# A change to a kernel

A Trainium2 kernel in raw Bass. Each change is traced through the code before it is run; then its result is given, and at the end why.

## The inputs

From the reference program:

~~~python
D_MODEL = 2048
BATCH = 1
SEQ = 256
DEPTH = 2
GDN_HEADS = 16
GDN_HEAD_DIM = 128
GDN_WIDTH = GDN_HEADS * GDN_HEAD_DIM
GDN_CHUNK = 64
CONV_K = 4
CONV_CH = 3 * GDN_WIDTH
SWA_Q_HEADS = 32
SWA_KV_HEADS = 4
SWA_HEAD_DIM = 64
SWA_GROUP = SWA_Q_HEADS // SWA_KV_HEADS
SWA_WIDTH = SWA_Q_HEADS * SWA_HEAD_DIM
SWA_KV_WIDTH = SWA_KV_HEADS * SWA_HEAD_DIM
WINDOW = 128
SWA_BLOCK = 128
ROPE_THETA = 10000.0
NORM_EPS = 1e-6
L2_EPS = 1e-6
SPLIT_SIZES = (CONV_CH, GDN_HEADS, GDN_HEADS, GDN_WIDTH,
               SWA_WIDTH, SWA_KV_WIDTH, SWA_KV_WIDTH, SWA_WIDTH,
               D_MODEL, D_MODEL)
IN_COLS = CONV_CH + 2 * GDN_HEADS + GDN_WIDTH + 2 * SWA_WIDTH + 2 * SWA_KV_WIDTH + 2 * D_MODEL
DEPTH_2 = 1
GRID_W = 64
D_ATTN = D_MODEL // 2
HEAD_DIM = 128
N_ATTN_HEADS = D_ATTN // HEAD_DIM
WIN_R = 8
WIN_C = 16
D_REC = D_MODEL - D_ATTN
REC_BLOCKS = 8
REC_BLOCK_W = D_REC // REC_BLOCKS
CONV_W = 4
C_RG = 8.0
D_IN_PROJ = 3 * D_ATTN + 2 * D_REC
D_PLE = 256
def setup_inputs(seed=0):
    out = dict(first_inputs(seed))
    for name, value in second_inputs(seed + 1).items():
        if name != "x":
            out[name + "_2"] = value
    return out
def setup_inputs(seed=0):
    import zlib
    import numpy as np
    out = dict(_drawn_inputs(seed))
    spreads = {}
    factors = {'norm_w': 3.577,
     'gdn_norm_w': 4.21,
     'swa_sinks': 8.0,
     'g_mix_pre_2': 2.748,
     'rpb_2': 8.0,
     'b_rg_a_2': 60.222,
     'b_rg_i_2': 30.931,
     'g_attn_out_2': 17.029,
     'g_rec_out_2': 16.956,
     'g_mix_post_2': 3.901,
     'g_ffn_pre_2': 3.738,
     'g_ffn_post_2': 18.267,
     'g_ple_pre_2': 32.152,
     'g_ple_post_2': 25.147,
     'conv_b_2': 4.267}
    for name, (base, spread) in spreads.items():
        noise = np.random.default_rng([zlib.crc32(name.encode()), seed]).standard_normal(out[name].shape)
        drawn = base * np.exp(spread * noise) if base else spread * noise
        out[name] = __import__('jax').numpy.asarray(drawn.astype(out[name].dtype))
    for name, factor in factors.items():
        out[name] = (out[name] * factor).astype(out[name].dtype)
    return out
~~~

## The kernel

This version passes the check below. Parts that the changes do not touch are left out, as marked.

~~~python
from contextlib import ExitStack
import numpy as np
import concourse.bass as bass
from concourse import mybir
F32 = mybir.dt.float32
F32R = mybir.dt.float32r
I32 = mybir.dt.int32
ALU = mybir.AluOpType
ACT = mybir.ActivationFunctionType
AX = mybir.AxisListType
P = 128
D = 2048
KT = D // P
T = 256
LAYERS = 2
HEADS = 16
PAIRS = HEADS // 2
KV = 4
DFF = 5632
FF_GROUPS = DFF // P // 4
# ... lines 21 to 24 left out
Q_PRE, Q_GDN, Q_END, Q_SWA, Q_OUT = 2, 2 * PAIRS, 8, 2 * KV, 4
Q_LAYER = Q_PRE + Q_GDN + Q_END + Q_SWA + Q_END + Q_OUT
Q_NA, Q_RG, Q_MIX, Q_FF, Q_PLE = 6, 4, 4, 3 * FF_GROUPS, 4
Q_SECOND = LAYERS * Q_LAYER
N_Q = Q_SECOND + Q_NA + Q_RG + Q_MIX + Q_FF + Q_PLE
CONST_AT, CONST_N = {}, 0
# ... lines 31 to 36 left out
PAR_AT, PAR_N = {}, 0
# ... lines 38 to 41 left out
SEC_AT, SEC_N = {}, 0
# ... lines 43 to 47 left out
class Steps:
# ... lines 49 to 54 left out
    def start(self, who):
        self.seen[who] = []
        if who == "act":
            self.seen["dma"] = []
    def done(self, inst, who, step):
        seen = self.seen.setdefault(who, [])
        assert step not in seen, (self.stage, who, step)
        seen.append(step)
        known = self.places.setdefault(who, [])
        if step not in known:
            known.append(step)
        assert known.index(step) == len(seen) - 1, (self.stage, who, step)
        inst.then_inc(self.sems[who], 16 if who == "dma" else 1)
    def wait_runs(self, eng, who, runs):
        assert who in self.seeded, (self.stage, who)
        eng.wait_ge(self.sems[who], runs * len(self.places.get(who, [])) + 1)
    def seed(self, eng, who):
        if who in self.seeded:
            eng.sem_inc(self.sems[who], 1)
    def wait(self, eng, who, step, run=0):
        known = self.places.get(who, [])
        at = known.index(step) + 1 if step in known else 1
        unit = 16 if who == "dma" else 1
        eng.wait_ge(self.sems[who], (run * len(known) + at) * unit + (1 if who in self.seeded else 0))
def build_program(nc, places, x_t, c_t, pos, stream, ada, ple_w, ple_x, rg_w, rpb, consts, params, params2, out_t, until=None):
    ctx = ExitStack()
    with ctx:
        def sb(name, shape, dt=F32):
            return ctx.enter_context(nc.sbuf_tensor(name, shape, dt))
        def sem(name):
# ... lines 85 to 94 stand in the diff
        C = sb("C", [P, CONST_N])
        PAR = sb("PAR", [P, LAYERS, PAR_N])
        SEC = sb("SEC", [P, SEC_N])
        WS = sb("WS", [P, 7168])
        KR = sb("KR", [P, KV, T])
        VB = sb("VB", [P, 2, KV * 64])
        ROPE = sb("ROPE", [P, 2, T])
        CA = sb("CA", [P, KT])
        MOD = sb("MOD", [P, 48])
# ... lines 104 to 107 left out
        PB = [ctx.enter_context(nc.psum_tensor(f"bank{i}", [P, 512], F32)) for i in range(8)]
        G = PB[0:2]
# ... lines 110 to 112 left out
        def const(name, a=0, b=None):
            at, n = CONST_AT[name]
            return C[:, at + a:at + (n if b is None else b)]
        def par(l, name, a=0, n=None):
            at, m = PAR_AT[name]
            return PAR[:, l, bass.ds(at + a, m if n is None else n)]
        def sec(name, a=0, n=None):
            at, m = SEC_AT[name]
            return SEC[:, bass.ds(at + a, m if n is None else n)]
        def ws(at, *shape, of=WS):
            n = int(np.prod(shape))
            v = of[:, at:at + n]
            if len(shape) == 2:
                v = v.rearrange("p (a b) -> p a b", b=shape[1])
            if len(shape) == 3:
                v = v.rearrange("p (a b c) -> p a b c", b=shape[1], c=shape[2])
            return v
# ... lines 130 to 134 left out
        lo_ready = sem("lo_ready")
        half_used = sem("half_used")
        tile_ready = sem("tile_ready")
        tile_taken = sem("tile_taken")
        const_in = sem("const_in")
        mod_ready = sem("mod_ready")
# ... lines 141 to 151 left out
        st_norm = stage("norm")
# ... lines 153 to 162 left out
        st_out = stage("out", seeded=("dve",))
        st_post, st_na, st_rgset, st_rg = stage("post"), stage("na", seeded=("pool",)), stage("rgset"), stage("rg", seeded=("pe", "dve"))
        st_gu, st_dn, st_zero, st_ple, st_gate = stage("gu", seeded=("dve",)), stage("dn", seeded=("dve",)), stage("zero"), stage("ple"), stage("gate", seeded=("dve",))
# ... lines 166 to 187 left out
        def pe_half(pe, q, sbk, k, fill, bank, xh, xl, token_major=False, between=None, tiles=None):
            out = G[bank]
            pe.wait_ge(lo_ready, q * 8 + (2 * sbk + k + 1))
            if k == 0:
                pe.wait_ge(tile_taken, fill + 1)
            s = (2 * sbk + k) % 4
            for j in range(KT // 2):
                if j == KT // 4 and between:
                    between()
                kt = k * (KT // 2) + j
                if tiles and kt % 4 == 0:
                    tiles(kt // 4)
                wh, wl = Wh[:, s, j * P:(j + 1) * P], Wl[:, s, j * P:(j + 1) * P]
                first, last = kt == 0, kt == KT - 1
                if token_major:
                    for tt in range(2):
                        o = out[:, tt * P:(tt + 1) * P]
                        ah, al = xh[:, kt, tt * P:(tt + 1) * P], xl[:, kt, tt * P:(tt + 1) * P]
                        pe.matmul(o, ah, wh, start=first and tt == 0, stop=False, skip_group_check=True)
                        pe.matmul(o, ah, wl, start=False, stop=False, skip_group_check=True)
                        mm = pe.matmul(o, al, wh, start=False, stop=last, skip_group_check=True)
                else:
                    pe.matmul(out[:, 0:T], wh, xh[:, kt, :], start=first, stop=False)
# ... lines 211 to 216 stand in the diff
            act.wait_ge(half_used, q * 8 + (n - 3))
            act.copy(Wh[:, n % 4, :], raw[:, (sbk + 2) % 4, k * (D // 2):(k + 1) * (D // 2)]).then_inc(hi_ready, 1)
        def dve_low(dve, q, sbk, k):
            n = 2 * sbk + 4 + k
            dve.wait_ge(hi_ready, q * 8 + n + 1)
            dve.tensor_tensor(Wl[:, n % 4, :], raw[:, (sbk + 2) % 4, k * (D // 2):(k + 1) * (D // 2)],
                              Wh[:, n % 4, :].bitcast(F32), ALU.subtract).then_inc(lo_ready, 1)
        def act_tile(act, q, sbk):
            act.wait_ge(half_used, q * 8 + (2 * sbk + 2))
        block = ctx.enter_context(nc.Block())
        @block.sync
        def _(sp):
# ... lines 229 to 232 left out
            sp.dma_start(Y[:, 0:1, :].bitcast(I32), pos).then_inc(const_in, 16)
            sp.dma_start(X[:], x_t).then_inc(x_in, 16)
            for s in range(4):
                sp.dma_start(raw[:, s, :], stream[s]).then_inc(landed[s], 16)
            with sp.Fori(1, N_Q if until is None else until) as q:
                for s in range(4):
                    sp.wait_ge(lo_ready, q * 8 + (2 * s - 6))
                    sp.dma_start(raw[:, s, :], stream[q * 4 + s]).then_inc(landed[s], 16)
            sp.wait_ge(x_final, 1)
            sp.dma_start(out_t, X[:]).then_inc(out_done, 16)
            sp.wait_ge(out_done, 16)
        def act_norm(act, run, src, wcol, bcol, split=False):
# ... lines 245 to 261 left out
        def dve_norm(dve, run, src, split=False):
# ... lines 263 to 273 left out
        def pe_norm(pe, run, split=False, whole=True):
# ... lines 275 to 296 left out
        def dve_setup(dve):
# ... lines 298 to 307 left out
            last, at = "turns", 0
            for n, part in enumerate(TWO_PI_PARTS):
                S.wait(dve, "dve", last)
                S.done(dve.scalar_tensor_tensor(rx[:, 2 + n % 2, :], rx[:, 1, :], -part, rx[:, at, :], ALU.mult, ALU.add), "dve", f"less{n}")
                last, at = f"less{n}", 2 + n % 2
# ... lines 313 to 335 left out
        def dve_ada(dve, l):
# ... lines 337 to 353 left out
            dve.scalar_tensor_tensor(NW[:], MOD[:, 16:32], 1.0, par(l, "norm_w"), ALU.add, ALU.mult).then_inc(mod_ready, 1)
# ... lines 355 to 365 left out
        def act_gate_slabs(act, l, j):
            for x in range(2):
                act.wait_ge(gm_used, l * GM + (j * 2 + (x + 2)))
                act.dma_start(gm_slab[x], ada[l, bass.ds(j * (2 * P) + x * P, P), 2 * D:3 * D]).then_inc(gm_in[x], 16)
        def dve_gate_slabs(dve, l, j):
            for x in range(2):
                dve.wait_ge(gm_in[x], (l * (KT // 2) + (j + 1)) * 16)
                dve.wait_ge(gm_used, l * GM + (j * 2 + (x + 3)))
                dve.scalar_tensor_tensor(gm_acc, gm_slab[x], CA[:, bass.ds(j * 2 + x, 1)], gm_acc, ALU.mult, ALU.add).then_inc(gm_used, 1)
# ... lines 375 to 380 left out
        def dve_gate(dve, l):
# ... lines 382 to 385 left out
            dve.tensor_scalar(MOD[:, 32:48], MOD[:, 32:48], 0.5, None, ALU.mult).then_inc(mod_ready, 1)
# ... lines 387 to 389 left out
        def pe_pre(pe, l):
            S = st_pre
            S.start("pe")
            for b in range(8):
                for k in range(2):
                    if b in (4, 5):
                        pe_half(pe, l * Q_LAYER + b // 4, b % 4, k, l * 184 + b, b % 2, Hh, Hl, token_major=True)
                    else:
                        pe_half(pe, l * Q_LAYER + b // 4, b % 4, k, l * 184 + b, b % 2, Hh, Hl,
                                tiles=normed(pe, l) if b == 0 else None)
                if b == 5:
                    for i in range(2):
                        pe.wait_ge(tile_taken, l * 184 + (2 * i + 4))
# ... lines 403 to 408 left out
        def act_pre(act, l):
            S = st_pre
            S.start("act")
            q = l * Q_LAYER
            for b in range(8):
                act_cast(act, q + b // 4, b % 4, 0)
# ... lines 415 to 420 stand in the diff
                    act.copy(VB[:, :, (b - 4) * P:(b - 3) * P], src[:, 0:T].rearrange("p (t c) -> p t c", t=2)).then_inc(tile_taken, 1)
                elif b == 6:
                    act.activation(ba[:, 0, :], src[0:HEADS, 0:T], ACT.Identity, scale=-1.0, bias=const("zero")[0:HEADS]).then_inc(tile_taken, 1)
                else:
                    act.activation(ba[:, 1, :], src[0:HEADS, 0:T], ACT.Identity, bias=par(l, "dt")[0:HEADS]).then_inc(tile_taken, 1)
            act.wait_ge(tile_taken, l * 184 + 8 + 2)
# ... lines 427 to 441 left out
        def dve_pre(dve, l):
# ... lines 443 to 445 left out
            st_norm.wait(dve, "dve", "lo3", l)
            S.done(dve.memset(cin[:, :, 0:3], 0.0), "dve", "zero")
            for b in range(8):
                dve_low(dve, q + b // 4, b % 4, 0)
                dve_low(dve, q + b // 4, b % 4, 1)
                if b == 5:
                    dve.wait_ge(tile_taken, l * 184 + 6)
# ... lines 453 to 472 left out
        LEVEL, SCAN = 5, 10
# ... lines 474 to 574 left out
        def act_gdn(act, l, i, gemm, chain):
# ... lines 576 to 580 left out
            def work(n):
                if n == 0:
                    st_cv.wait(act, "dve", "conv3_3", r)
                    S.done(act.activation(tmp[:, 0:4, :], cs[:, 0:4, :], ACT.Tanh, scale=0.5), "act", "tanh")
                    S.wait_runs(act, "dve", r)
                    S.done(act.dma_start(gb[:], rows_d[:, bass.ds(c * 2, 2), :].partition_broadcast(P)), "dma", "gb")
                    S.done(act.activation(zs, zin, ACT.Tanh, scale=0.5), "act", "tanh_z")
                    S.wait(act, "dve", "silu", r)
                    S.done(act.activation(tmp[:, 0:4, :], cs[:, 0:4, :], ACT.Square), "act", "sq")
                if n == 3:
                    S.wait(act, "pe", "ssq", r)
                    for h in range(2):
                        S.done(act.activation(tmp[:, 2 * h:2 * h + 2, :], B[h][:, :].rearrange("p (a b) -> p a b", b=T), ACT.Ln, bias=const("eps4")), "act", f"ln{h}")
                    for h in range(2):
                        S.wait(act, "act", f"ln{h}", r)
                        S.done(act.activation(tmp[:, 2 * h:2 * h + 2, :], tmp[:, 2 * h:2 * h + 2, :], ACT.Exp, scale=-0.5,
                                              bias=const("zero" if h else "lnq")), "act", f"rs{h}")
                if n == 3:
                    S.wait(act, "pool", "E2", r)
                    S.done(act.activation(E[:, :, :], E[:, :, :], ACT.Exp, scale=-1.0), "act", "decay")
                    S.wait(act, "dve", "conv5_3", r)
                    S.done(act.activation(tmp[:, 4:6, :], cs[:, 4:6, :], ACT.Tanh, scale=0.5), "act", "tanh_v")
                    S.done(act.activation(cdec, gb[:, 0, :, 63::64], ACT.Exp), "act", "cdec")
                    S.wait(act, "act", "cdec", r)
                    S.done(act.activation(gb[:, 0], gb[:, 0], ACT.Exp), "act", "exp_gc")
                if n == SCAN:
                    S.wait(act, "pe", "U", r)
                    S.done(act.copy(U[:], u4(B[0][:, :])), "act", "U")
                if n == SCAN + 4:
                    S.wait(act, "pe", "o3", r)
                    S.done(act.activation(osq, B[5][:, :].rearrange("p (a b) -> p a b", b=T), ACT.Square), "act", "osq")
                    S.done(act.copy(ot, B[5][:, :].rearrange("p (a b) -> p a b", b=T)), "act", "ot")
                if n == SCAN + 5:
                    S.wait(act, "pe", "ossq", r)
                    S.done(act.activation(osq, B[4][:, :].rearrange("p (a b) -> p a b", b=T), ACT.Ln, scale=1.0 / P, bias=const("eps")), "act", "o_ln")
                    S.wait(act, "act", "o_ln", r)
                    S.done(act.activation(osq, osq, ACT.Exp, scale=-0.5, bias=const("zero")), "act", "o_rs")
            for n in range(16):
                if chain:
                    work(n)
                if gemm:
                    b, k = n // 2, n % 2
                    act_cast(act, q + b // 4, b % 4, k)
                    if k:
# ... lines 625 to 629 left out
                        dst = zin[:, b, :] if b < 2 else cin[:, b - 2, 3:3 + T]
# ... lines 631 to 654 left out
        def dve_gdn(dve, l, i, gemm, chain):
# ... lines 656 to 670 left out
            def before(n):
# ... lines 672 to 681 left out
                if LEVEL <= n < LEVEL + 5:
                    s = 2 << (n - LEVEL)
                    at = 64 * (n - LEVEL)
# ... lines 685 to 703 left out
            def after(n):
# ... lines 705 to 725 left out
                if LEVEL <= n < LEVEL + 5:
# ... lines 727 to 729 left out
                    if n < LEVEL + 4:
                        S.wait(dve, "pe", f"MZ{s}", r)
                        mm = upper(Mm, s)
# ... lines 733 to 753 left out
            def next_conv(n):
                if n == SCAN + 3:
                    st_cv.start("dve")
                if n == SCAN + 4:
                    if chain:
                        S.wait(dve, "pe", "o3", r)
                    dve.wait_ge(tile_taken, l * 184 + 8 + i * 8 + 6 + 2)
# ... lines 761 to 773 left out
            if gemm and chain:
                dve_low(dve, q + 1, 3, 1)
# ... lines 776 to 782 stand in the diff
                if half == 0:
                    st_gdn.wait(pe, "dve", "o_lo", l * PAIRS + PAIRS - 1)
                else:
# ... lines 786 to 796 stand in the diff
                S.start("act")
                if half == 0:
                    act_gate_slabs(act, l, j)
                r, q = l * Q_END + j, l * Q_LAYER + q0 + j
                S.wait_runs(act, "dve", r)
# ... lines 802 to 812 stand in the diff
            with dve.Fori(0, Q_END) as j:
                S.start("dve")
                r, q = l * Q_END + j, l * Q_LAYER + q0 + j
# ... lines 816 to 828 stand in the diff
        Pm = [ws(4096, 2, 384), ws(4864, 2, 384)]
        qsin = ws(4096, 4, T)
# ... lines 831 to 835 left out
        def pe_swa(pe, l, g, gemm, chain):
# ... lines 837 to 841 left out
            def before(n):
                if n == 0:
                    pe.wait_ge(tile_taken, l * 184 + 104 + c * 8 + 8 + 2)
# ... lines 845 to 883 left out
        def act_swa(act, l, g, gemm, chain):
# ... lines 885 to 889 left out
            def work(n):
                t = n // 4
                if n == 0:
                    S.done(act.activation(zsb, zx, ACT.Tanh, scale=0.5), "act", "tanh_z")
                    S.done(act.copy(kg, KR[:, bass.ds(c, 1), :].rearrange("p a b -> p (a b)")), "act", "kg")
                    S.done(act.copy(vg, VB[:, :, bass.ds(c * 64, 64)]), "act", "vg")
                if n % 4 == 2 and n < 16:
                    S.wait(act, "dve", f"negm{t}", r)
                    for h in range(2):
                        for x, (a, b) in enumerate(((0, 128), (128, 384))):
                            m = 2 * h + x
                            S.done(act.activation(Pm[t % 2][:, h, a:b], Pm[t % 2][:, h, a:b], ACT.Exp, scale=0.125,
                                                  bias=negm[:, m:m + 1], accum_out=den[:, m:m + 1]), "act", f"exp{t}_{m}")
                    S.done(act.activation(esink, esink, ACT.Exp), "act", f"esink{t}")
                if n % 4 == 0 and n:
                    t = n // 4 - 1
                    S.wait(act, "pe", f"turn{t}", r)
                    for h in range(2):
                        x = act.copy(PT[:, h, :], B[2 + h][:, 0:384])
                    S.done(x, "act", f"PT{t}")
                if n % 4 == 2 and n > 2:
                    t = n // 4 - 1
                    S.wait(act, "dve", f"o{t}", r)
                    S.done(act.copy(Oh[:, bass.ds(c * 4 + t, 1), :].rearrange("p a b -> p (a b)"), of), "act", f"hi{t}")
            for n in range(16):
                if chain:
                    work(n)
                if gemm:
                    b, k = n // 2, n % 2
                    act_cast(act, q + b // 4, b % 4, k)
                    if k:
# ... lines 921 to 926 stand in the diff
                act.wait_ge(tile_taken, l * 184 + 104 + g * 8 + 8 + 2)
            if chain:
                work(16)
                work(18)
        def dve_swa(dve, l, g, gemm, chain):
            S, q = st_swa, l * Q_LAYER + Q_PRE + Q_GDN + Q_END + 2 * g
# ... lines 933 to 936 left out
            def before(n):
                t = n // 4
                if n == 0:
                    dve.wait_ge(tile_taken, l * 184 + 104 + c * 8 + 8 + 2)
# ... lines 941 to 975 left out
                if n % 4 == 2 and n > 2:
# ... lines 977 to 983 left out
                    at = bass.ds(c * 4 + t, 1)
# ... lines 985 to 995 left out
        def act_out(act, l):
# ... lines 997 to 999 left out
            S_end.wait(act, "dve", "y", l * Q_END + Q_END - 1)
# ... lines 1001 to 1015 stand in the diff
            for g in range(4):
                S.wait(dve, "act", f"hi{g}", l)
                S.done(dve.tensor_tensor(Hl[:, 4 * g:4 * g + 4, :], Y[:, 4 * g:4 * g + 4, :],
                                         Hh[:, 4 * g:4 * g + 4, :].bitcast(F32), ALU.subtract), "dve", f"lo{g}")
# ... lines 1020 to 1032 stand in the diff
            with pe.Fori(0, Q_OUT) as j:
# ... lines 1034 to 1040 stand in the diff
            for g in range(4):
                S.wait(pe, "act", f"sq{g}", run)
                for j in range(4 * g, 4 * g + 4):
                    i = pe.matmul(B[0][:, 0:T], ones, sq_of[:, j, :], start=j == 0, stop=j == KT - 1)
            S.done(i, "pe", "sum")
        def act_post(act, run, src):
# ... lines 1047 to 1076 left out
        Q2, F2 = Q_SECOND, LAYERS * 184
        def pe_na(pe, i):
            S = st_na
            S.start("pe")
            for h in range(5):
                x = (h - 1) % 2
                if h:
                    pe.wait_ge(tile_taken, i * 12 + (F2 + 3 * h + 2))
# ... lines 1085 to 1105 left out
        def act_na(act, i):
            S = st_na
            S.start("act")
            for h in range(5):
                x = (h - 1) % 2
                for n in range(6):
# ... lines 1112 to 1129 left out
                    if h < 4:
# ... lines 1131 to 1133 left out
                        if k:
                            if h >= 2 and n == 1:
                                S.wait(act, "pe", f"score{h - 2}", i)
                            if h >= 2 and n == 5:
# ... lines 1138 to 1143 stand in the diff
                                act.copy((qh, kh)[n // 2][h % 2], src).then_inc(tile_taken, 1)
        def pool_na(pool, i):
# ... lines 1146 to 1191 left out
        def dve_rgset(dve):
# ... lines 1193 to 1200 left out
            at = SEC_AT["b_a"][0]
# ... lines 1202 to 1222 left out
        def act_rg(act, i, gemm, chain):
# ... lines 1224 to 1227 left out
            for b in range(4):
# ... lines 1229 to 1255 left out
                if gemm:
# ... lines 1257 to 1259 left out
                    dst = yin[:, b // 2, :] if b % 2 else xin[:, b // 2, 2:2 + T]
                    act.copy(dst, G[b % 2][:, 0:T]).then_inc(tile_taken, 1)
        def dve_rg(dve, i, gemm, chain):
# ... lines 1263 to 1266 left out
            for b in range(4):
                if chain and b == 0:
                    S.wait_runs(dve, "dve", r)
                    dve.wait_ge(tile_taken, r * 4 + (F_R + 4 + 2))
# ... lines 1271 to 1298 left out
                if chain and b == 3:
# ... lines 1300 to 1307 left out
                        S.done(dve.tensor_tensor_scan(hh[:, 2 * m + 1, ::-1], aa[:, 2 * m + 1, ::-1], gi_t[:, 2 * m + 1, ::-1], 0.0, ALU.mult, ALU.add), "dve", f"bwd{m}")
                    S.wait(dve, "dve", "bwd1", r)
# ... lines 1310 to 1333 stand in the diff
        Q_F, F_F = Q_M + Q_MIX, F_M + 16
        Q_P, F_P = Q_F + Q_FF, F_F + 16 * FF_GROUPS
        fg, ft, fu = ws(0, 4, T), ws(1024, 4, T), ws(2048, 4, T)
        fd = [ws(3072, 2, T), ws(3584, 2, T)]
        fo = ws(4096, 4, T)
# ... lines 1339 to 1345 stand in the diff
            S.start("act")
            S.wait_runs(act, "dve", run)
# ... lines 1348 to 1360 stand in the diff
            S.done(act.copy(Oh[:, 4 * par_:4 * par_ + 4, :], fo), "act", "hi")
        def dve_gu(dve, q, f, run):
            st_gu.start("dve")
# ... lines 1364 to 1372 stand in the diff
            S.wait(dve, "act", "hi", run)
            S.done(dve.tensor_tensor(Ol[:, 4 * par_:4 * par_ + 4, :], fo, Oh[:, 4 * par_:4 * par_ + 4, :].bitcast(F32), ALU.subtract), "dve", "lo")
        def pe_dn(pe, q, f, run, par_, hidden):
            st_gu.wait(pe, "dve", "lo", run)
            for b in range(4):
                for k in range(2):
                    pe.wait_ge(lo_ready, q * 8 + (2 * b + k + 1))
                    pe.wait_ge(tile_taken, f + (2 * b + k + 1))
                    s = (2 * b + k) % 4
                    for t in range(2):
                        for x in range(4):
                            at = (t * 4 + x) * P
                            o = G[k][:, t * T:(t + 1) * T]
                            wh, wl = Wh[:, s, at:at + P], Wl[:, s, at:at + P]
# ... lines 1387 to 1390 left out
                    m.then_inc(half_used, 1)
        def act_dn(act, q, f, run, par_, hidden):
            S = st_dn
            S.start("act")
            for b in range(4):
                for k in range(2):
                    act_cast(act, q, b, k)
                    h = 2 * b + k
                    if h < 2:
                        S.wait_runs(act, "dve", run)
# ... lines 1401 to 1406 stand in the diff
        def dve_dn(dve, q, f, run, par_, hidden):
            S = st_dn
            S.start("dve")
            for b in range(4):
                for k in range(2):
                    dve_low(dve, q, b, k)
                    h = 2 * b + k
                    dve.wait_ge(tile_taken, f + (h + 1 + 2))
# ... lines 1415 to 1429 left out
        plw, px, pg = ws(0, KT, 2 * P), ws(4096, 2, T), ws(4608, 4, T)
# ... lines 1431 to 1440 left out
        def act_ple(act):
            S = st_ple
            S.start("act")
            st_norm.wait(act, "pe", "sum", 5)
            S.done(act.dma_start(plw, ple_w), "dma", "ple_w")
            S.done(act.dma_start(px, ple_x), "dma", "ple_x")
# ... lines 1447 to 1456 stand in the diff
            with pe.Fori(0, 2) as i:
                pe_na(pe, i)
            pe_rg(pe, 0, True, False)
            with pe.Fori(1, Q_RG) as i:
# ... lines 1461 to 1474 stand in the diff
            act_post(act, 0, X)
            st_post.wait(act, "dve", "x3", 0)
            act_norm(act, 2, X, sec("mix_pre"), None)
            with act.Fori(0, 2) as i:
# ... lines 1479 to 1482 left out
            with act.Fori(1, Q_RG) as i:
                act_rg(act, i, True, True)
            act_rg(act, Q_RG, False, True)
# ... lines 1486 to 1496 stand in the diff
            act_norm(act, 4, X, sec("ffn_pre"), None)
            st_norm.wait(act, "dve", "lo3", 4)
            feed_forward(act, act_gu, act_hidden, act_dn)
            st_dn.wait(act, "dve", "y7", FF_GROUPS - 1)
            act_post(act, 2, Y)
            st_post.wait(act, "dve", "x3", 2)
# ... lines 1503 to 1514 stand in the diff
            dve_post(dve, 0, X, "final", False)
            st_post.wait(dve, "dve", "x3", 0)
            dve_norm(dve, 2, X)
            with dve.Fori(0, 2) as i:
# ... lines 1519 to 1521 left out
            with dve.Fori(1, Q_RG) as i:
                dve_rg(dve, i, True, True)
# ... lines 1524 to 1530 stand in the diff
            st_norm.wait(dve, "act", "hi3", 4)
            st_norm.wait(dve, "dve", "lo3", 4)
            st_zero.start("dve")
            st_zero.done(dve.memset(Y[:], 0.0), "dve", "zero_y")
# ... lines 1535 to 1537 left out
            dve_post(dve, 2, Y, "ffn_post", True)
            st_post.wait(dve, "dve", "x3", 2)
# ... lines 1540 to 1552 stand in the diff
            dve.tensor_scalar(RS[0:1, 0, 0:1], RS[0:1, 0, 0:1], 1.0, None, ALU.mult).then_inc(x_final, 1)
        @block.gpsimd
        def _(pool):
            seed(pool, "pool")
            with pool.Fori(0, LAYERS) as l:
                with pool.Fori(0, PAIRS) as c:
# ... lines 1559 to 1582 left out
        def _(act):
            act.sem_inc(tile_taken, 2)
# ... lines 1585 to 1587 left out
            for n in range(4):
                act.wait_ge(landed[n // 2], 16)
                act.copy(Wh[:, n, :], raw[:, n // 2, (n % 2) * (D // 2):(n % 2 + 1) * (D // 2)]).then_inc(hi_ready, 1)
            with act.Fori(0, LAYERS) as l:
                act_ada(act, l)
                act.wait_ge(mod_ready, l * 2 + 1)
# ... lines 1594 to 1643 left out
def constants():
    c = np.zeros((P, CONST_N), np.float32)
    def put(name, v):
        at, n = CONST_AT[name]
# ... lines 1648 to 1670 left out
    half = np.float32(32)
# ... lines 1672 to 1678 left out
def stream_of(x):
    out = []
    for l in range(LAYERS):
# ... lines 1682 to 1690 left out
        gated = [np.stack([blocks(g), blocks(np.asarray(p[l]))], 1).reshape(32, P, D) for g, p in ((ga, x["proj_a"]), (gb, x["proj_b"]))]
# ... lines 1692 to 1712 left out
def arrays_of(x):
# ... lines 1714 to 1727 left out
    at = np.arange(T)
# ... lines 1729 to 1741 left out
    for core in (scratch, nc):
# ... lines 1743 to 1754 left out
~~~

## The check

Each version is built for the chip and then run in the instruction-level simulator with its race detector on. The run must end, and the outputs must be finite and agree with the reference within bounds. A version can fail by a data race, a semaphore race, a deadlock, NaN or inf, wrong values, a read of memory that it has not written, or a refusal by the build. The simulator fills memory that was never written with NaN and refuses most reads of bytes that still belong to an earlier tile.

## Change 1, to the kernel above

~~~diff
--- before.py
+++ after.py
@@ -85,10 +85,9 @@
             return ctx.enter_context(nc.semaphore(name))
         X = sb("X", [P, KT, T])
         Y = sb("Y", [P, KT, T])
-        Hh = sb("Hh", [P, KT, T], F32R)
-        Hl = sb("Hl", [P, KT, T], F32R)
-        Oh = sb("Oh", [P, KT, T], F32R)
-        Ol = sb("Ol", [P, KT, T], F32R)
+        H = sb("H", [P, KT, 2, T], F32R)
+        O = sb("O", [P, KT, 2, T], F32R)
+        Hh, Hl, Oh, Ol = H[:, :, 0, :], H[:, :, 1, :], O[:, :, 0, :], O[:, :, 1, :]
         raw = sb("raw", [P, 4, D])
         Wh = sb("Wh", [P, 4, D // 2], F32R)
         Wl = sb("Wl", [P, 4, D // 2], F32R)
@@ -211,6 +210,24 @@
                     pe.matmul(out[:, 0:T], wh, xl[:, kt, :], start=False, stop=False)
                     mm = pe.matmul(out[:, 0:T], wl, xh[:, kt, :], start=False, stop=last)
             mm.then_inc(half_used, 1)
+        def pe_wide(pe, q, sbk, k, fill, bank, x, tiles=None):
+            out = G[bank]
+            pe.wait_ge(lo_ready, q * 8 + (2 * sbk + k + 1))
+            if k == 0:
+                pe.wait_ge(tile_taken, fill + 1)
+            s = (2 * sbk + k) % 4
+            for j in range(KT // 2):
+                kt = k * (KT // 2) + j
+                if tiles and kt % 4 == 0:
+                    tiles(kt // 4)
+                wh, wl = Wh[:, s, j * P:(j + 1) * P], Wl[:, s, j * P:(j + 1) * P]
+                pe.matmul(out[:, :], wh, x[:, kt, :, :], start=kt == 0, stop=False)
+                mm = pe.matmul(out[:, 0:T], wl, x[:, kt, 0, :], start=False, stop=kt == KT - 1)
+            mm.then_inc(half_used, 1)
+        def dve_tile(dve, q, sbk, fill, bank, dst):
+            dve.wait_ge(half_used, q * 8 + (2 * sbk + 2))
+            dve.wait_ge(tile_taken, fill + 2)
+            return dve.tensor_reduce(dst, G[bank][:, :].rearrange("p (x t) -> p t x", x=2), AX.X, ALU.add).then_inc(tile_taken, 1)
         def act_cast(act, q, sbk, k):
             n = 2 * sbk + 4 + k
             act.wait_ge(landed[(sbk + 2) % 4], (q + ((sbk + 2) // 4 + 1)) * 16)
@@ -415,6 +432,8 @@
                 act_cast(act, q + b // 4, b % 4, 1)
                 act_tile(act, q + b // 4, b % 4)
                 src = G[b % 2]
+                if b == 0:
+                    act.wait_ge(tile_taken, l * 184 + 2)
                 if b < 4:
                     act.copy(kx[:, b, :], src[:, 0:T]).then_inc(tile_taken, 1)
                 elif b < 6:
@@ -776,7 +795,7 @@
             if chain:
                 S.wait(dve, "act", "o_hi", r)
                 S.done(dve.tensor_tensor(Ol[:, bass.ds(c * 2, 2), :], ot, Oh[:, bass.ds(c * 2, 2), :].bitcast(F32), ALU.subtract), "dve", "o_lo")
-        ev, ev2 = ws(0, 4, T), ws(1024, 2, T)
+        ev, ev2, et = ws(0, 4, T), ws(1024, 2, T), ws(5632, 2, T)
         def pe_end(pe, l, half):
             q0, f0 = (Q_PRE + Q_GDN, 72) if half == 0 else (Q_PRE + Q_GDN + Q_END + Q_SWA, 136)
             with pe.Fori(0, Q_END) as j:
@@ -786,11 +805,10 @@
                     st_swa.wait(pe, "dve", "lo3", l * KV + KV - 1)
                 for b in range(4):
                     for k in range(2):
-                        xh, xl = (Oh, Ol) if b % 2 else (Hh, Hl)
-                        pe_half(pe, l * Q_LAYER + q0 + j, b, k, l * 184 + f0 + j * 4 + b, b % 2, xh, xl)
+                        pe_wide(pe, l * Q_LAYER + q0 + j, b, k, l * 184 + f0 + j * 4 + b, b % 2, O if b % 2 else H)
         def act_end(act, l, half):
             S = st_end[half]
-            q0 = Q_PRE + Q_GDN if half == 0 else Q_PRE + Q_GDN + Q_END + Q_SWA
+            q0, f0 = (Q_PRE + Q_GDN, 72) if half == 0 else (Q_PRE + Q_GDN + Q_END + Q_SWA, 136)
             if half == 0:
                 st_gdn.wait(act, "dve", "o_lo", l * PAIRS + PAIRS - 1)
             with act.Fori(0, Q_END) as j:
@@ -802,11 +820,9 @@
                 for b in range(4):
                     act_cast(act, q, b, 0)
                     act_cast(act, q, b, 1)
-                    act_tile(act, q, b)
                     if b % 2:
-                        act.copy(ev[:, b, :], G[b % 2][:, 0:T]).then_inc(tile_taken, 1)
-                    else:
-                        act.activation(ev[:, b, :], G[b % 2][:, 0:T], ACT.Tanh, scale=0.5).then_inc(tile_taken, 1)
+                        act.wait_ge(tile_taken, l * 184 + f0 + j * 4 + (b + 2))
+                        S.done(act.activation(et[:, b // 2, :], ev[:, b - 1, :], ACT.Tanh, scale=0.5), "act", f"tanh{b // 2}")
         def dve_end(dve, l, half):
             S = st_end[half]
             q0, f0 = (Q_PRE + Q_GDN, 72) if half == 0 else (Q_PRE + Q_GDN + Q_END + Q_SWA, 136)
@@ -816,13 +832,15 @@
                 for b in range(4):
                     dve_low(dve, q, b, 0)
                     dve_low(dve, q, b, 1)
+                    dve_tile(dve, q, b, l * 184 + f0 + j * 4 + b, b % 2, ev[:, b, :])
                     if half == 0 and b == 0:
                         dve_gate_slabs(dve, l, j)
                 dve.wait_ge(tile_taken, l * 184 + f0 + j * 4 + 4 + 2)
+                S.wait(dve, "act", "tanh1", r)
                 if half == 0:
-                    S.done(dve.scalar_tensor_tensor(Y[:, bass.ds(j * 2, 2), :], ev[:, 0::2, :], 1.0, ev[:, 1::2, :], ALU.add, ALU.mult), "dve", "y")
+                    S.done(dve.scalar_tensor_tensor(Y[:, bass.ds(j * 2, 2), :], et, 1.0, ev[:, 1::2, :], ALU.add, ALU.mult), "dve", "y")
                 else:
-                    S.done(dve.scalar_tensor_tensor(ev2, ev[:, 0::2, :], 1.0, ev[:, 1::2, :], ALU.add, ALU.mult), "dve", "part")
+                    S.done(dve.scalar_tensor_tensor(ev2, et, 1.0, ev[:, 1::2, :], ALU.add, ALU.mult), "dve", "part")
                     S.wait(dve, "dve", "part", r)
                     S.done(dve.tensor_tensor(Y[:, bass.ds(j * 2, 2), :], Y[:, bass.ds(j * 2, 2), :], ev2, ALU.add), "dve", "y")
         qx, zx, qr, zsb = ws(0, 4, T), ws(1024, 4, T), ws(2048, 4, T), ws(3072, 4, T)
@@ -921,6 +939,8 @@
                         if chain and b == 0:
                             S.wait(act, "dve", "rot", r)
                         act_tile(act, q + b // 4, b % 4)
+                        if b == 0:
+                            act.wait_ge(tile_taken, l * 184 + 104 + g * 8 + 2)
                         dst = zx[:, b, :] if b < 4 else qx[:, b - 4, :]
                         act.copy(dst, G[b % 2][:, 0:T]).then_inc(tile_taken, 1)
             if gemm:
@@ -1001,15 +1021,11 @@
             for g in range(4):
                 S.done(act.copy(Hh[:, 4 * g:4 * g + 4, :], Y[:, 4 * g:4 * g + 4, :]), "act", f"hi{g}")
             q0 = Q_PRE + Q_GDN + 2 * Q_END + Q_SWA
-            act.wait_ge(mod_ready, l * 2 + 2)
             with act.Fori(0, Q_OUT) as j:
                 q = l * Q_LAYER + q0 + j
-                st_out.wait_runs(act, "dve", l * Q_OUT + j)
                 for b in range(4):
                     act_cast(act, q, b, 0)
                     act_cast(act, q, b, 1)
-                    act_tile(act, q, b)
-                    act.activation(ev[:, b, :], G[b % 2][:, 0:T], ACT.Copy, scale=MOD[:, bass.ds(j * 4 + (32 + b), 1)]).then_inc(tile_taken, 1)
         def dve_out(dve, l):
             S = st_y
             S.start("dve")
@@ -1020,13 +1036,16 @@
             q0 = Q_PRE + Q_GDN + 2 * Q_END + Q_SWA
             with dve.Fori(0, Q_OUT) as j:
                 st_out.start("dve")
-                q = l * Q_LAYER + q0 + j
+                dve.wait_ge(mod_ready, l * 2 + 2)
+                q, f = l * Q_LAYER + q0 + j, l * 184 + 168 + j * 4
                 for b in range(4):
                     dve_low(dve, q, b, 0)
                     dve_low(dve, q, b, 1)
-                dve.wait_ge(tile_taken, l * 184 + 168 + j * 4 + 4 + 2)
-                at = bass.ds(j * 4, 4)
-                st_out.done(dve.tensor_tensor(X[:, at, :], X[:, at, :], ev, ALU.add), "dve", "x")
+                    dve_tile(dve, q, b, f + b, b % 2, ev[:, b, :])
+                    dve.wait_ge(tile_taken, f + (b + 3))
+                    at = bass.ds(j * 4 + b, 1)
+                    i = dve.scalar_tensor_tensor(X[:, at, :], ev[:, b:b + 1, :], MOD[:, bass.ds(j * 4 + (32 + b), 1)], X[:, at, :], ALU.mult, ALU.add)
+                st_out.done(i, "dve", "x")
             st_out.wait(dve, "dve", "x", l * Q_OUT + Q_OUT - 1)
         def pe_out(pe, l):
             q0 = Q_PRE + Q_GDN + 2 * Q_END + Q_SWA
@@ -1034,7 +1053,7 @@
                 st_y.wait(pe, "dve", "lo3", l)
                 for b in range(4):
                     for k in range(2):
-                        pe_half(pe, l * Q_LAYER + q0 + j, b, k, l * 184 + 168 + j * 4 + b, b % 2, Hh, Hl)
+                        pe_wide(pe, l * Q_LAYER + q0 + j, b, k, l * 184 + 168 + j * 4 + b, b % 2, H)
         def pe_post(pe, run):
             S = st_post
             S.start("pe")
@@ -1138,6 +1157,8 @@
                                 S.wait(act, "pe", f"pv{h - 2}", i)
                             act_tile(act, q, b % 4)
                             src = G[b % 2][:, 0:T]
+                            if n == 1 and h == 0:
+                                act.wait_ge(tile_taken, i * 12 + (F2 + 2))
                             if n == 5:
                                 act.copy(vh[h % 2], src.rearrange("p (t c) -> p t c", t=2)).then_inc(tile_taken, 1)
                             else:
@@ -1310,24 +1331,25 @@
                     S.done(dve.tensor_tensor(xc, hh[:, 0::2, :], hh[:, 1::2, :], ALU.add), "dve", "both")
                     S.wait(dve, "dve", "both", r)
                     S.done(dve.scalar_tensor_tensor(Y[:, bass.ds(r * 2 + 8, 2), :], xc, 0.25, gel, ALU.mult, ALU.mult), "dve", "rec")
-        def gemm_loop(eng, who, q0, f0, count, xh, xl, ready, evac=None, work=None):
+        def gemm_loop(eng, who, q0, f0, count, evac=None, work=None):
             with eng.Fori(0, count) as j:
-                gemm_body(eng, who, j + q0, j, j * 4 + f0, xh, xl, ready, evac, work)
-        def gemm_body(eng, who, q, j, f, xh, xl, ready, evac, work, ahead=4):
+                gemm_body(eng, who, j + q0, j, j * 4 + f0, evac, work)
+        def gemm_body(eng, who, q, j, f, evac, work, ahead=4):
             for b in range(4):
                 if who == "pe":
-                    ready(eng)
                     for k in range(2):
-                        pe_half(eng, q, b, k, f + b, b % 2, xh, xl)
+                        pe_wide(eng, q, b, k, f + b, b % 2, H)
                 if who == "act":
                     if b < ahead:
                         act_cast(eng, q, b, 0)
                         act_cast(eng, q, b, 1)
-                    act_tile(eng, q, b)
-                    evac(j, b, G[b % 2][:, 0:T])
-                if who == "dve" and b < ahead:
-                    dve_low(eng, q, b, 0)
-                    dve_low(eng, q, b, 1)
+                    if work:
+                        work(j, b, f)
+                if who == "dve":
+                    if b < ahead:
+                        dve_low(eng, q, b, 0)
+                        dve_low(eng, q, b, 1)
+                    dve_tile(eng, q, b, f + b, b % 2, evac(j, b))
             if who == "dve" and work:
                 work(j, f)
         Q_M, F_M = Q_R + Q_RG, F_R + 16
@@ -1339,7 +1361,7 @@
         def pe_gu(pe, q, f, run):
             for b in range(8):
                 for k in range(2):
-                    pe_half(pe, q + b // 4, b % 4, k, f + b, b % 2, Hh, Hl,
+                    pe_wide(pe, q + b // 4, b % 4, k, f + b, b % 2, H,
                             tiles=normed(pe, 4) if b == 0 and isinstance(run, int) else None)
         def act_gu(act, q, f, run):
             S = st_gu
@@ -1348,13 +1370,9 @@
             for b in range(8):
                 act_cast(act, q + b // 4, b % 4, 0)
                 act_cast(act, q + b // 4, b % 4, 1)
-                act_tile(act, q + b // 4, b % 4)
-                src = G[b % 2][:, 0:T]
-                if b % 2 == 0:
-                    S.done(act.activation(ft[:, b // 2, :], src, ACT.Tanh, scale=0.5), "act", f"t{b}")
-                    act.copy(fg[:, b // 2, :], src).then_inc(tile_taken, 1)
-                else:
-                    act.copy(fu[:, b // 2, :], src).then_inc(tile_taken, 1)
+                if b % 2:
+                    act.wait_ge(tile_taken, f + (b + 2))
+                    S.done(act.activation(ft[:, b // 2, :], fg[:, b // 2, :], ACT.Tanh, scale=0.5), "act", f"t{b}")
         def act_hidden(act, f, run, par_):
             S = st_gu
             S.wait(act, "dve", "f", run)
@@ -1364,9 +1382,11 @@
             for b in range(8):
                 dve_low(dve, q + b // 4, b % 4, 0)
                 dve_low(dve, q + b // 4, b % 4, 1)
+                dve_tile(dve, q + b // 4, b % 4, f + b, b % 2, (fu if b % 2 else fg)[:, b // 2, :])
         def dve_hidden(dve, f, run, par_):
             S = st_gu
             dve.wait_ge(tile_taken, f + (8 + 2))
+            S.wait(dve, "act", "t7", run)
             S.done(dve.scalar_tensor_tensor(fo, ft, 1.0, fg, ALU.add, ALU.mult), "dve", "silu")
             S.wait(dve, "dve", "silu", run)
             S.done(dve.scalar_tensor_tensor(fo, fo, 0.5, fu, ALU.mult, ALU.mult), "dve", "f")
@@ -1401,6 +1421,8 @@
                     else:
                         S.wait(act, "dve", f"y{h - 2}", run)
                     act.wait_ge(half_used, q * 8 + (h + 1))
+                    if h == 0:
+                        act.wait_ge(tile_taken, f + 2)
                     act.copy(fd[k], G[k][:, :].rearrange("p (a b) -> p a b", b=T)).then_inc(tile_taken, 1)
                 if b == 1 and hidden:
                     act_hidden(act, *hidden)
@@ -1447,10 +1469,12 @@
             for j in range(KT):
                 S.wait(act, "pe", f"ple{j}")
                 S.done(act.activation(Y[:, j, :], B[1 + j % 4][:, 0:T], ACT.Copy, scale=0.5), "act", f"ple{j}")
-        def ple_gate_evac(act):
-            def evac(j, b, src):
-                act.activation(pg[:, b, :], src, ACT.Tanh, scale=0.5).then_inc(tile_taken, 1)
-            return evac
+        def act_gate_tanh(act):
+            def work(j, b, f):
+                st_gate.start("act") if b == 0 else None
+                act.wait_ge(tile_taken, f + (b + 3))
+                st_gate.done(act.activation(pg[:, b, :], pg[:, b, :], ACT.Tanh, scale=0.5), "act", f"tanh{b}")
+            return work
         def pe_second(pe):
             pe_post(pe, 0)
             pe_norm(pe, 2)
@@ -1461,14 +1485,14 @@
                 pe_rg(pe, i, True, True)
             pe_rg(pe, Q_RG, False, True)
             pe_norm(pe, 3, split=True)
-            gemm_loop(pe, "pe", Q_M, F_M, Q_MIX, Hh, Hl, lambda e: None)
+            gemm_loop(pe, "pe", Q_M, F_M, Q_MIX)
             pe_post(pe, 1)
             pe_norm(pe, 4, whole=False)
             feed_forward(pe, pe_gu, None, pe_dn)
             pe_post(pe, 2)
             pe_norm(pe, 5)
             pe_ple(pe)
-            gemm_loop(pe, "pe", Q_P, F_P, Q_PLE, Hh, Hl, lambda e: None)
+            gemm_loop(pe, "pe", Q_P, F_P, Q_PLE)
             pe_post(pe, 3)
         def act_second(act):
             st_out.wait(act, "dve", "x", LAYERS * Q_OUT - 1)
@@ -1486,11 +1510,7 @@
             st_rg.wait(act, "dve", "rec", Q_RG - 1)
             at = SEC_AT["attn_out"][0]
             act_norm(act, 3, Y, SEC[:, at:at + 16], None, split=True)
-            def into_y(j, b, src):
-                act.copy(Y[:, bass.ds(j * 4 + b, 1), :].rearrange("p a b -> p (a b)"), src).then_inc(tile_taken, 1)
-            with act.Fori(0, Q_MIX) as j:
-                st_norm.wait(act, "dve", "lo3", 3)
-                gemm_body(act, "act", j + Q_M, j, j * 4 + F_M, Hh, Hl, None, into_y, None)
+            gemm_loop(act, "act", Q_M, F_M, Q_MIX)
             act.wait_ge(tile_taken, F_M + 16 + 2)
             act_post(act, 1, Y)
             st_post.wait(act, "dve", "x3", 1)
@@ -1503,12 +1523,10 @@
             act_norm(act, 5, X, sec("ple_pre"), None)
             st_norm.wait(act, "dve", "lo3", 5)
             act_ple(act)
-            ev_ = ple_gate_evac(act)
+            gate_tanh = act_gate_tanh(act)
             with act.Fori(0, Q_PLE - 1) as j:
-                st_gate.wait_runs(act, "dve", j)
-                gemm_body(act, "act", j + Q_P, j, None, Hh, Hl, None, ev_, None)
-            st_gate.wait_runs(act, "dve", Q_PLE - 1)
-            gemm_body(act, "act", Q_P + Q_PLE - 1, Q_PLE - 1, None, Hh, Hl, None, ev_, None, ahead=2)
+                gemm_body(act, "act", j + Q_P, j, j * 4 + F_P, None, gate_tanh)
+            gemm_body(act, "act", Q_P + Q_PLE - 1, Q_PLE - 1, F_P + 12, None, gate_tanh, ahead=2)
             st_gate.wait(act, "dve", "gated", Q_PLE - 1)
             act_post(act, 3, Y)
         def dve_second(dve):
@@ -1524,7 +1542,9 @@
             dve_rg(dve, Q_RG, False, True)
             st_rg.wait(dve, "dve", "rec", Q_RG - 1)
             dve_norm(dve, 3, Y, split=True)
-            gemm_loop(dve, "dve", Q_M, F_M, Q_MIX, None, None, None)
+            st_norm.wait(dve, "dve", "lo3", 3)
+            gemm_loop(dve, "dve", Q_M, F_M, Q_MIX, lambda j, b: Y[:, bass.ds(j * 4 + b, 1), :].rearrange("p a b -> p (a b)"))
+            dve.wait_ge(tile_taken, F_M + 16 + 2)
             dve_post(dve, 1, Y, "mix_post", True)
             st_post.wait(dve, "dve", "x3", 1)
             dve_norm(dve, 4, X)
@@ -1540,13 +1560,15 @@
             dve_norm(dve, 5, X)
             def gated(j, f):
                 st_gate.start("dve")
-                dve.wait_ge(tile_taken, f + (4 + 2))
+                st_gate.wait(dve, "act", "tanh3", j)
                 at = bass.ds(j * 4, 4) if not isinstance(j, int) else slice(4 * j, 4 * j + 4)
                 st_gate.done(dve.scalar_tensor_tensor(Y[:, at, :], pg, 1.0, Y[:, at, :], ALU.add, ALU.mult), "dve", "gated")
             st_ple.wait(dve, "act", f"ple{KT - 1}")
             with dve.Fori(0, Q_PLE - 1) as j:
-                gemm_body(dve, "dve", j + Q_P, j, j * 4 + F_P, None, None, None, None, gated)
-            gemm_body(dve, "dve", Q_P + Q_PLE - 1, Q_PLE - 1, F_P + 12, None, None, None, None, gated, ahead=2)
+                st_gate.wait_runs(dve, "dve", j)
+                gemm_body(dve, "dve", j + Q_P, j, j * 4 + F_P, lambda j, b: pg[:, b, :], gated)
+            st_gate.wait_runs(dve, "dve", Q_PLE - 1)
+            gemm_body(dve, "dve", Q_P + Q_PLE - 1, Q_PLE - 1, F_P + 12, lambda j, b: pg[:, b, :], gated, ahead=2)
             st_gate.wait(dve, "dve", "gated", Q_PLE - 1)
             dve_post(dve, 3, Y, "ple_post", True)
             st_post.wait(dve, "dve", "x3", 3)
~~~

### Trace

1. The diff, in order.
 - `Hh, Hl, Oh, Ol` become views of `H` and `O`, both [P,16,2,256] F32R.
 - New `pe_wide` writes all 512 columns of `G[bank]`. New `dve_tile` reduces the two halves into SBUF and increments `tile_taken`.
 - `act_pre`, `act_swa`, `act_na` and `act_dn` gain a `tile_taken` wait before their first tile.
 - End stages: `et = ws(5632, 2, T)`; DVE evacuates to `ev`, ACT does the tanh.
 - Out stage: DVE evacuates and applies `MOD`; `mod_ready` and `wait_runs` leave ACT.
 - `gemm_loop`/`gemm_body` lose `ready`, `xh` and `xl`; mix goes into `Y` from DVE.
 - gu: DVE fills `fg` and `fu`, ACT fills `ft`. Gate: DVE fills `pg`, ACT does tanh in place.

2. Views. Old sizes: four tensors of 16·256·4 = 16384 bytes per partition. New: two of 32768. Space is unchanged. `x[:, kt, :, :]` is one contiguous run of 512 elements. `Oh[:, bass.ds(c * 4 + t, 1), :].rearrange("p a b -> p (a b)")` now merges a dim of step 512 with a run of 256. Its count is 1, so the addresses are the same 256 elements. Whether the builder folds such a dim is not printed, and the data is right.

3. Arithmetic of `pe_wide`. For kt = 0, `start=True` over 512 columns: 0..255 = wh·xh, 256..511 = wh·xl. Then wl·xh adds to 0..255. For kt = 8 (k = 1) both accumulate; kt = 15 ends with `stop=True` on 0..255. The sum of halves is wh·xh + wl·xh + wh·xl, the old three products. 512 fp32 is exactly one 2 KiB bank. Could the upper half lose its accumulation because it never sees `stop`? The Trainium skill's PSUM page says `last_mm` has no observable effect and, for matmuls like these, only a `first_mm` clears bits; there is one per tile, and it covers the whole bank. The narrow matmul sits inside the started region, so its bits are set. The numbers hold.

4. `dve_tile` operand. `rearrange("p (x t) -> p t x", x=2)` gives [P,256,2]; the reduction over X gives [P,256]. There is one PSUM input and an fp32 SBUF output, legal for VectorE. The upper half was written by the wide matmul of the same tile, so no unwritten byte is read.

5. `tile_taken` now has two incrementing engines. Can a wait be met by the wrong increment? It starts at 2, so tile f makes it f+3. `dve_tile` waits `fill + 2`, so it increments only after all earlier tiles. ACT needs the same at each handover from DVE:
 - end half 0 covers 72..103; swa starts at 104 and waits `l * 184 + 104 + g * 8 + 2` at b = 0.
 - swa ends at 135; end half 1 starts at 136 on DVE, which waits 138.
 - out covers 168..183; the next `act_pre` waits `l * 184 + 2`, for l = 1 that is 186 = 183+3.
 - after layer 1, `act_na` waits `F2 + 2` with F2 = 368: 370 = 367+3.
 - mix, gu and gate are on DVE and wait for themselves; gu to dn has `if h == 0: act.wait_ge(tile_taken, f + 2)`.
 Every handover is fenced.

6. PE against evacuation. PE tile b waits `fill + 1`, so tile b-2 has been taken. Bank b%2 is overwritten only after the reduce from it has completed. No bank is read by DVE while PE writes it.

7. End stage, j = 0. DVE writes `ev[0]`, count f+3; `ev[1]`, f+4. ACT at b = 1 waits f+3 and reads `ev[0]`; at b = 3 it waits f+5, the count after tile 2, and reads `ev[2]`. DVE then waits f+6 and `tanh1`, the second ACT step; ACT is in order, so `et` is complete. Could `ev` of j = 1 overwrite one still read by `y` of j = 0? ACT does `S.wait_runs(act, "dve", r)` before its first cast, and `dve_low` waits for that cast through `hi_ready` before `dve_tile`. `et` and `ev2` are ordered by the same `wait_runs` and by `tanh1`. The reuse is closed.

8. Does `et` at 5632..6143 meet other data? `ev` is 0..1023, `ev2` 1024..1535, and `WS` has 7168. In half 0 the gate slabs and `gm_acc` are live, and their addresses stand in left-out lines. The printed lines show no overlap. For earlier stages, PE waits `o_lo` or `lo3` of the last run before tile 0, and ACT writes `et` only after DVE has taken that tile.

9. Deadlock in the end and gu loops. ACT at b does both casts, then waits for tile b-1. DVE tile b-1 needs PE half 2(b-1)+1, whose weights were cast and lowered two sub-blocks earlier. The casts of b wait `half_used` up to 2b+2, and PE tile b needs only tile b-2 taken. Nothing points back. In the gate, ACT waits `f + (b + 3)` after its casts of b; DVE takes tile b after lowering b. This also moves.

10. Out stage. DVE waits `mod_ready` ≥ l·2+2; its own `dve_gate` makes that increment earlier in its stream. Tile b: count f+b+3, waited before `ev[b]` is read, as the Trainium skill's VectorE page requires for a same-engine read after write. Next j rewrites `ev[0]` without a wait on `st_out`: is the old read over? `dve_tile` waits f'+2, which includes the increment of tile 3 of the previous j. That instruction follows the read of `ev[0]` on the DVE queue, which the skill's PSUM page calls strict FIFO. For `ev[3]` the wait is for tile 2 of the same j, again later than the read.

11. Mix. DVE writes `Y` after `st_norm.wait(dve, "dve", "lo3", 3)`, and PE enters after `pe_norm(pe, 3, split=True)`. Tiles land at `Y[j*4+b]`, 16 in all; both `act_post` and `dve_post` are preceded by a wait for F_M+18 = 15+3 past F_M.

12. gu. At odd b ACT waits f+(b+2): for b = 7, f+9 = tile 6 taken, and `fg[3]` is tile 6. DVE waits f+10 and `t7` before `silu`. ACT steps are t1, t3, t5, t7, hi, five per run, in a fixed order. `ft` of the next run is held by `wait_runs`; `fg` is rewritten only after DVE has passed `t7`.

13. Gate. Run j: DVE waits `wait_runs(dve, "dve", j)`, that is j+1 on a seeded semaphore, satisfied by the seed for j = 0 and by `gated` later. ACT turns `pg[b]` after f+b+3; `gated` waits `tanh3` at 4j+4. The last call uses F_P+12 and `ahead=2`, with all four tiles and tanhs still made. Counts match.

14. Weighing. The riskiest new access is DVE's rewriting of `ev` and the shared `tile_taken`; `dve.wait_ge(tile_taken, fill + 2)` and the added ACT waits close both. What remains uncertain is unprinted: the slab addresses beside `et`, the treatment of the wide group, and the builder's treatment of the size-1 merge. No printed line leads to a failure, so the forecast is that the version should pass.

Verdict before the run: it passes the check (chance of passing: 80 in 100).

### Result

The version passed the check. It also gave the right result on a Trainium2 chip.

## Why change 1 passed

A near version failed with a data race:

~~~text
RaceCondition: Single-core race (core 0)
WRITE(WS) without proper synchronization with prior op READ(WS) which is DVE instruction #3634, but this WRITE is only synchronized with DVE instructions through #3633.
Prior Instruction I-14614 : DVE TensorScalarPtr out=[dt.float32@Y_set:R[DVE_tmp_14612][[4096, 128], [1, 1024]]] in=[dt.float32@WS_set+4608:[[7168, 128], [1, 1024]], 1, dt.float32@Y_set:R[DVE_tmp_14612][[4096, 128], [1, 1024]]] op0=AluOpType.add reverse0=False op1=AluOpType.mult reverse1=False apply_transpose=False is_tensor_scalar_addr=False is_scalar_tensor_tensor=True is_tensor_tensor_scan=False negate_second_output=False  update:S[gate_dve_done]++1
[cut]
~~~

From that version to this one:

~~~diff
--- before.py
+++ after.py
@@ -1566,5 +1566,7 @@
             st_ple.wait(dve, "act", f"ple{KT - 1}")
             with dve.Fori(0, Q_PLE - 1) as j:
+                st_gate.wait_runs(dve, "dve", j)
                 gemm_body(dve, "dve", j + Q_P, j, j * 4 + F_P, lambda j, b: pg[:, b, :], gated)
+            st_gate.wait_runs(dve, "dve", Q_PLE - 1)
             gemm_body(dve, "dve", Q_P + Q_PLE - 1, Q_PLE - 1, F_P + 12, lambda j, b: pg[:, b, :], gated, ahead=2)
             st_gate.wait(dve, "dve", "gated", Q_PLE - 1)
~~~

The easiest place to break is `pg` in the gate loop. DVE now writes it through `dve_tile`, ACT applies tanh in place, and DVE's `gated` step reads it. The next pass's first `dve_tile` overwrites `pg`. Its `dve.wait_ge(tile_taken, fill + 2)` reaches only the increment of tile 3 of the previous pass, and `gated` is issued after that tile.

`st_gate.wait_runs(dve, "dve", j)` closes the gap. `gated` is the only DVE step of the stage and the semaphore is seeded, so the wait is for j + 1: the seed for j = 0, then the `gated` of pass j - 1. `st_gate.wait_runs(dve, "dve", Q_PLE - 1)` does the same before the last body.

The near version lacks exactly these two lines. Its message names the prior read, a DVE instruction on `WS_set+4608` of 1024 elements, which is `pg`, updating `gate_dve_done`. It says the write is ordered only through #3633, while the read is #3634. The writing instruction is cut off; it is likely the next `dve_tile`.

The deciding rule comes from the message together with the repair, which adds waits on DVE alone: a later DVE write needs a wait or an explicit drain after an earlier DVE read of the same bytes. The PSUM page calls the VectorE queue strict FIFO, and the VectorE page measures only read-after-write hazards. The near version on a chip: not run.

The trace in hindsight. The forecast was right. Step 13 decided it: it quotes `wait_runs(dve, "dve", j)` with the right value, j+1. It never says that this wait protects the reads of `pg` by `gated` from the next tile's write.

Step 14 is false where it says of the rewriting of `ev` and the shared `tile_taken` that `fill + 2` "and the added ACT waits close both". In the end stage `fill + 2` reaches only tile 3 of the previous pass, and `y` (in half 1 `part`) reads `ev` after it; `S.wait_runs(act, "dve", r)` closes that, as step 7 found.

Step 12 covers ACT's read of `fg`, but gives no reason for DVE's own reads of `fg` by `silu` and of `fu` by `f`; `S.wait_runs(act, "dve", run)` before the first cast of the next run orders both.

Steps 2 and 8 left the size-1 merge and the slab addresses open, on unprinted facts; the pass settles that the build accepts the views and that no race was found in this run.

To carry over. When evacuation of a looped buffer moves from ACT to DVE, check that each DVE write waits on a semaphore raised by, or after, the last DVE read of the same bytes in the previous pass, or follows an explicit drain, since the tile counter may stop one instruction short.
